# A change to a kernel

A Trainium2 kernel in Tile for eight cores. Each change is traced through the code before it is run; then its result is given, and at the end why.

## The inputs

From the reference program:

~~~python
D_MODEL = 1024
BATCH = 1
SEQ = 1024
DEPTH = 1
D_MIX = D_MODEL
NSA_HEADS = 8
NSA_KV_HEADS = 2
NSA_HEAD_DIM = 64
NSA_WIDTH = NSA_HEADS * NSA_HEAD_DIM
NSA_KV_WIDTH = NSA_KV_HEADS * NSA_HEAD_DIM
CMP_LEN = 32
CMP_STRIDE = 16
CMP_HIDDEN = 2 * NSA_HEAD_DIM
SLC_BLOCK = 64
SLC_TOPN = 16
WINDOW = 512
Q_BLOCK = 128
HG_HEADS = 4
HG_KEY_DIM = 128
HG_VAL_DIM = 128
HG_WIDTH = HG_HEADS * HG_VAL_DIM
HG_CHUNK = 64
ROPE_THETA = 500000.0
ROT_DIM = NSA_HEAD_DIM // 4
D_FF = 4 * D_MODEL
EPS = 1e-6
NEG = -1e30
IN_SPLITS = (NSA_WIDTH, NSA_KV_WIDTH, NSA_KV_WIDTH, NSA_KV_WIDTH, NSA_KV_WIDTH,
             NSA_KV_WIDTH, NSA_KV_WIDTH, NSA_HEADS * 3,
             HG_HEADS * HG_KEY_DIM, HG_HEADS * HG_KEY_DIM, HG_WIDTH, HG_WIDTH)
D_IN = sum(IN_SPLITS)
kernel_name = 'hymba_nsa_hgrn2_block'
_drawn_inputs = setup_float32
def setup_float32(seed: int = 0) -> dict:
    key = jax.random.key(0)
    ks = jax.random.split(key, 18)
    f32 = jnp.float32
    def w(k, shape, fan_in):
        return jax.random.normal(k, shape, f32) * fan_in ** -0.5
    def gain(k, shape):
        return 1.0 + 0.02 * jax.random.normal(k, shape, f32)
    L = DEPTH
    return {
        'x': jax.random.normal(ks[0], (BATCH, SEQ, D_MODEL), f32),
        'attn_norm': gain(ks[1], (L, D_MODEL)),
        'w_in': w(ks[2], (L, D_MODEL, D_IN), D_MODEL),
        'q_norm': gain(ks[3], (L, NSA_HEAD_DIM)),
        'k_norm': gain(ks[4], (L, NSA_HEAD_DIM)),
        'cmp_pe_k': 0.02 * jax.random.normal(ks[5], (L, CMP_LEN, NSA_HEAD_DIM), f32),
        'cmp_w1_k': w(ks[6], (L, CMP_LEN * NSA_HEAD_DIM, CMP_HIDDEN), CMP_LEN * NSA_HEAD_DIM),
        'cmp_w2_k': w(ks[7], (L, CMP_HIDDEN, NSA_HEAD_DIM), CMP_HIDDEN),
        'cmp_pe_v': 0.02 * jax.random.normal(ks[8], (L, CMP_LEN, NSA_HEAD_DIM), f32),
        'cmp_w1_v': w(ks[9], (L, CMP_LEN * NSA_HEAD_DIM, CMP_HIDDEN), CMP_LEN * NSA_HEAD_DIM),
        'cmp_w2_v': w(ks[10], (L, CMP_HIDDEN, NSA_HEAD_DIM), CMP_HIDDEN),
        'nsa_out_norm': gain(ks[11], (L, NSA_WIDTH)),
        'hgrn_lb': 0.5 * jax.random.normal(ks[12], (L + 1, HG_HEADS * HG_KEY_DIM), f32),
        'hgrn_out_norm': gain(ks[13], (L, HG_VAL_DIM)),
        'w_out': w(ks[14], (L, D_MIX, D_MODEL), D_MIX),
        'mlp_norm': gain(ks[15], (L, D_MODEL)),
        'w_mlp_in': w(ks[16], (L, D_MODEL, D_FF), D_MODEL),
        'w_mlp_out': w(ks[17], (L, D_FF, D_MODEL), D_FF),
    }
def setup_float32(seed=0):
    import zlib
    import numpy as np
    out = dict(_drawn_inputs(seed))
    spreads = {}
    factors = {'attn_norm': 3.052,
     'q_norm': 7.249,
     'k_norm': 8.0,
     'cmp_pe_k': 47.903,
     'nsa_out_norm': 36.96,
     'hgrn_out_norm': 7.829,
     'mlp_norm': 11.148,
     'cmp_pe_v': 8.0}
    for name, (base, spread) in spreads.items():
        noise = np.random.default_rng([zlib.crc32(name.encode()), seed]).standard_normal(out[name].shape)
        drawn = base * np.exp(spread * noise) if base else spread * noise
        out[name] = __import__('jax').numpy.asarray(drawn.astype(out[name].dtype))
    for name, factor in factors.items():
        out[name] = (out[name] * factor).astype(out[name].dtype)
    return out
def setup_inputs():
    return {k: jnp.asarray(v).astype(jnp.bfloat16) for k, v in setup_float32(0).items()}
~~~

## The kernel

This version passes the check below. Parts that the changes do not touch are left out, as marked.

~~~python
import numpy as np
import ml_dtypes
import concourse.bass as bass
import concourse.tile as tile
from concourse import mybir
F32 = mybir.dt.float32
F16 = mybir.dt.float16
BF = mybir.dt.bfloat16
U8 = mybir.dt.uint8
ALU = mybir.AluOpType
AF = mybir.ActivationFunctionType
AX = mybir.AxisListType
P = 128
S = 1024
D = 1024
NEG = -1e30
EPS = 1e-6
RG = [list(range(8))]
def input_shard_spec():
    return {}
def _consts():
    i = np.arange(128)
    ident = np.eye(128, dtype=np.float32)
# ... lines 24 to 38 left out
    cc = np.concatenate([c, c], 1).reshape(8, 128, 16).transpose(1, 0, 2).reshape(128, 128)
    ss = np.concatenate([-s, s], 1).reshape(8, 128, 16).transpose(1, 0, 2).reshape(128, 128)
    cf = np.concatenate([cc, ss], 1).astype(np.float32)
    lm = np.zeros((128, 7, 64), np.uint8)
# ... lines 43 to 49 left out
def kernel(tc, ins, outs):
# ... lines 51 to 57 left out
    k.lm_d = nc.inline_tensor(lm_np, name="lm")
# ... lines 59 to 62 left out
    k.cb = pp.tile([P, 640], BF, name="cbt")
    k.ident = pp.tile([P, P], F16, name="ident16")
    k.y_send = pp.tile([P, 8, 256], F16, name="y_send")
    y_recv = pp.tile([P, 8, 256], F16, name="y_recv")
    k.xown = pp.tile([P, D], BF, name="xown")
    k.wout = pp.tile([P, 8, D], BF, name="wout")
    k.w1 = pp.tile([P, 8, 4096], BF, name="w1")
    k.g_attn = pp.tile([P, 8], BF, name="g_attn")
    k.g_attn32 = pp.tile([P, 8], F32, name="g_attn32")
    k.g_mlp = pp.tile([P, 8], BF, name="g_mlp")
    k.g_no = pp.tile([P, 4], BF, name="g_no")
    k.eps = pp.tile([P, 1], F32, name="epst")
# ... lines 75 to 78 left out
    with tc.collective(replica_groups=RG, shared_outs=[y_recv[:]], sems=1) as cc:
        (recv,) = cc.sems
        inc = cc.remote_dma_broadcast_einops(y_recv[:], k.y_send[:], remote_sem=recv, rearrange="R p S f -> S p R f")
        cc.wait_inc(recv, inc, acquire=[y_recv[:]])
    _rows(k, y_recv, outs[0])
    persist.__exit__(None, None, None)
def _load_rows(k):
    nc, ins = k.nc, k.ins
    nc.sync.dma_start(out=k.xown[:], in_=ins["x"][0, bass.ds(k.pid * P, P), :])
    nc.sync.dma_start(out=k.g_mlp[:], in_=ins["mlp_norm"][0].rearrange("(kt p) -> p kt", p=P))
    nc.sync.dma_start(out=k.g_no[:], in_=ins["nsa_out_norm"][0].rearrange("(kt p) -> p kt", p=P))
    nc.sync.dma_start(out=k.wout[:], in_=ins["w_out"][0].rearrange("(kt p) n -> p kt n", p=P))
    w1v = ins["w_mlp_in"][0].rearrange("(kt p) n -> p kt n", p=P)
    for q in range(4):
        nc.sync.dma_start(out=k.w1[:, :, q * 1024:(q + 1) * 1024], in_=w1v[:, :, q * 1024:(q + 1) * 1024])
def _rope(nc, eng, zg, r1, r2, ct, st):
    a, n = zg.shape[1], zg.shape[2]
    eng.tensor_tensor(out=r1, in0=zg[:, :, :, 0:16], in1=ct.unsqueeze(2).to_broadcast([P, a, n, 16]), op=ALU.mult)
    eng.tensor_tensor(out=r2[:, :, :, 0:8], in0=zg[:, :, :, 8:16], in1=st[:, :, 0:8].unsqueeze(2).to_broadcast([P, a, n, 8]), op=ALU.mult)
    eng.tensor_tensor(out=r2[:, :, :, 8:16], in0=zg[:, :, :, 0:8], in1=st[:, :, 8:16].unsqueeze(2).to_broadcast([P, a, n, 8]), op=ALU.mult)
    eng.tensor_tensor(out=zg[:, :, :, 0:16], in0=r1, in1=r2, op=ALU.add)
def _nsa(k):
    tc, nc, ins, wv, ident = k.tc, k.nc, k.ins, k.wv, k.ident
    pid = k.pid % 4
    grp = pid // 2
    with tc.sbuf_pool(name="nsa", bufs=1) as sp, tc.sbuf_pool(name="nsaw", bufs=2) as sw:
        wl = sp.tile([P, 8, 390], BF, name="wl")
        wg = sp.tile([P, 8, 390], F16, name="wg")
        xT = sp.tile([P, 8, S], BF, name="xT")
# ... lines 108 to 115 left out
        cf = sp.tile([P, 256], F32, name="cf_t")
        nc.sync.dma_start(out=k.cb[:], in_=k.cb_d[:])
        nc.sync.dma_start(out=cf[:], in_=k.cf_d[:])
        gqk = sp.tile([P, 2, 64], BF, name="gqk")
# ... lines 120 to 124 left out
        ctab = cf[:, 0:128].rearrange("p (r e) -> p r e", e=16)
        stab = cf[:, 128:256].rearrange("p (r e) -> p r e", e=16)
        ones = sp.tile([P, 1], BF, name="ones1")
        QA = sp.tile([P, 2, 2, S], F16, name="QA")
        TK = sp.tile([P, 2, S], F16, name="TK")
        V3 = sp.tile([P, 8, 2, 65], F16, name="V3")
        gt = sp.tile([P, 8, 4], F32, name="gt")
# ... lines 132 to 141 left out
        gB = sp.tile([P, 4, 64], F16, name="gB")
        nc.vector.tensor_scalar(out=gB[:, 0:2, :], in0=gqk[:, 0:1, :].to_broadcast([P, 2, 64]), scalar1=0.125, scalar2=None, op0=ALU.mult)
        nc.vector.tensor_copy(out=gB[:, 2:4, :], in_=gqk[:, 1:2, :].to_broadcast([P, 2, 64]))
        r8 = sp.tile([P, 8], F32, name="r8")
        e8 = sp.tile([P, 8], F32, name="e8")
        zg_all = sp.tile([P, 8, 4, 64], F16, name="zg_all")
        with tc.psum_pool(name="ps_z", bufs=1) as ps:
            z = [ps.tile([P, 512], F32, name=f"z{rt}") for rt in range(8)]
            for kt in range(8):
                xsq = sw.tile([P, S], BF, tag="xsq", bufs=3)
# ... lines 152 to 158 left out
            for rt in range(8):
# ... lines 160 to 163 left out
                sq = sw.tile([P, 4, 64], F32, tag="sq")
                ss = sw.tile([P, 4], F32, tag="ss")
                rr = sw.tile([P, 4], F32, tag="rr")
# ... lines 167 to 178 left out
                r1 = sw.tile([P, 1, 4, 16], F32, tag="r1")
                r2 = sw.tile([P, 1, 4, 16], F32, tag="r2")
                _rope(nc, nc.gpsimd, zg, r1[:], r2[:], ctab[:, rt:rt + 1, :], stab[:, rt:rt + 1, :])
        with tc.psum_pool(name="ps_a", bufs=2, reuse_waits="tile") as ps:
            for rt in range(8):
                ts = slice(rt * P, (rt + 1) * P)
                pT = ps.tile([64, 4, P], F16, tag="pT", bufs=1)
# ... lines 186 to 189 left out
                O = ps.tile([P, 4, 65], F32, tag="O", bufs=1)
                for b in range(2):
# ... lines 192 to 194 left out
                    nm = sw.tile([P, 3, 2], F32, tag="nm", bufs=4)
                    for ci in range(nch):
# ... lines 197 to 199 left out
                        Sn = ps.tile([P, 2, 512], F32, tag="Sn")
# ... lines 201 to 217 left out
                    for h in range(2):
                        PT = sw.tile([P, 8, P], F16, tag="PT", bufs=3)
                        for c0 in range(0, nb, 4):
                            c1 = min(nb, c0 + 4)
                            ST = ps.tile([P, 4, P], F32, tag="ST")
# ... lines 223 to 231 left out
                eg = sw.tile([P, 4], F32, tag="eg")
                co = sw.tile([P, 4], F32, tag="co")
                om = sw.tile([P, 4, 64], F32, tag="om")
# ... lines 235 to 240 left out
def _hgrn(k):
    tc, nc, ins, wv, ident = k.tc, k.nc, k.ins, k.wv, k.ident
    hd = k.pid % 4
    grp = hd // 2
    with tc.sbuf_pool(name="hg", bufs=1) as sp, tc.sbuf_pool(name="hgw", bufs=2) as sw:
        wls = [sw.tile([P, 8, 262], BF, tag="wl", name=f"wl{j}") for j in range(3)]
        wg = sp.tile([P, 8, 774], F16, name="wgh")
        xT = sp.tile([P, 8, S], BF, name="xTh")
# ... lines 249 to 257 left out
        lbt = sp.tile([P, 2], BF, name="lbt")
        for j in range(2):
            nc.sync.dma_start(out=lbt[:, j:j + 1], in_=ins["hgrn_lb"][j:j + 1, bass.ds(hd * P, P)].rearrange("a p -> p a"))
        go = sp.tile([P, P], BF, name="go")
        nc.sync.dma_start(out=go[:], in_=ins["hgrn_out_norm"][0].partition_broadcast(P))
        nc.sync.dma_start(out=k.cb[:], in_=k.cb_d[:])
        lm = sp.tile([P, 7, 64], U8, name="lm_t")
        nc.sync.dma_start(out=lm[:].rearrange("p a b -> p (a b)"), in_=k.lm_d[:])
        cf = sp.tile([P, 256], F32, name="cf_h")
        nc.sync.dma_start(out=cf[:], in_=k.cf_d[:])
        gqk = sp.tile([P, 2, 64], BF, name="gqkh")
        nc.sync.dma_start(out=gqk[:, 0, :], in_=ins["q_norm"][0].partition_broadcast(P))
        nc.sync.dma_start(out=gqk[:, 1, :], in_=ins["k_norm"][0].partition_broadcast(P))
        w1c = sp.tile([P, 2, 16, 128], BF, name="w1c")
        nc.sync.dma_start(out=w1c[:, 0], in_=ins["cmp_w1_k"][0].rearrange("(j p) n -> p j n", p=P))
        nc.sync.dma_start(out=w1c[:, 1], in_=ins["cmp_w1_v"][0].rearrange("(j p) n -> p j n", p=P))
        w2c = sp.tile([P, 2, 64], BF, name="w2c")
        nc.sync.dma_start(out=w2c[:, 0, :], in_=ins["cmp_w2_k"][0])
        nc.sync.dma_start(out=w2c[:, 1, :], in_=ins["cmp_w2_v"][0])
        pe = sp.tile([P, 2, 16], BF, name="pe")
        nc.sync.dma_start(out=pe[:, 0, :], in_=ins["cmp_pe_k"][0].rearrange("(j a) d -> (a d) j", a=2))
        nc.sync.dma_start(out=pe[:, 1, :], in_=ins["cmp_pe_v"][0].rearrange("(j a) d -> (a d) j", a=2))
        cm = sp.tile([P, 1536], BF, name="cm_t")
# ... lines 281 to 284 left out
        ctab = cf[:, 0:128].rearrange("p (r e) -> p r e", e=16)
        stab = cf[:, 128:256].rearrange("p (r e) -> p r e", e=16)
        mh = sp.tile([P, 64], F32, name="mhalf")
        ones = sp.tile([P, P], BF, name="onesb")
        avg = sp.tile([P, 1], F32, name="avg")
        QC = sp.tile([P, 2, S], F16, name="QC")
        TC = sp.tile([P, 2, S], F16, name="TC")
        kcA = sp.tile([P, P], F16, name="kcA")
        vcA = sp.tile([P, 65], F16, name="vcA")
# ... lines 294 to 308 left out
        gB = sp.tile([P, 3, 64], F16, name="gBh")
        nc.vector.tensor_scalar(out=gB[:, 0:2, :], in0=gqk[:, 0:1, :].to_broadcast([P, 2, 64]), scalar1=0.125, scalar2=None, op0=ALU.mult)
        nc.vector.tensor_copy(out=gB[:, 2:3, :], in_=gqk[:, 1:2, :])
        th = sp.tile([P, 6], F32, name="lbth")
        tot = sp.tile([P, 2048], F16, name="tot")
        Q0 = sp.tile([P, S], F16, name="Q0")
        Qb = sp.tile([P, S], F16, name="Qb")
        K0 = sp.tile([P, S], F16, name="K0")
        Kb = sp.tile([P, S], F16, name="Kb")
        V = sp.tile([P, 8, P], F16, name="V")
        G = sp.tile([P, 8, P], F16, name="G")
        AT = sp.tile([P, 8, P], F16, name="AT")
        rb = sp.tile([P, S], F32, name="rb")
        r8 = sp.tile([P, 8], F32, name="r8h")
        rh8 = sp.tile([P, 8], F32, name="rh8")
        e8 = sp.tile([P, 8], F32, name="e8h")
        gt = sp.tile([P, 8, 6], F32, name="gth")
        vcn = sp.tile([P, 8, 64], F16, name="vcn")
        zg_all = sp.tile([P, 8, 3, 64], F16, name="zgh")
        Pc = sp.tile([P, 2, S], F16, name="Pc")
        ST = sp.tile([P, 9, P], F32, name="St")
        S16 = sp.tile([P, 8, P], F16, name="S16")
        KN = sp.tile([P, 8, P], F16, name="KN")
        tc32 = sp.tile([P, 8], F32, name="tc32")
        ssum = sp.tile([P, 8], F32, name="ssum")
        rr8 = sp.tile([P, 8], F32, name="rrh")
        with tc.psum_pool(name="ps_h", bufs=8) as ps:
            def bank(nm, shape=(P, 512), dt=F32):
                return ps.tile(list(shape), dt, tag="b", name=nm)
            pf = [bank(f"pf{n}") for n in range(2)]
            pq = [bank(f"pq{n}") for n in range(2)]
            pss = [bank(f"pss{n}") for n in range(2)]
            for kt in range(8):
                xsq = sw.tile([P, S], BF, tag="xsq")
# ... lines 343 to 353 left out
            for rt in range(8):
                nc.tensor.matmul(pr[:, rt:rt + 1], rb[:, rt * P:(rt + 1) * P], avg[:], start=True, stop=True)
            nc.vector.tensor_copy(out=r8[:], in_=pr[:])
            nc.vector.tensor_scalar(out=rh8[:], in0=r8[:], scalar1=0.5, scalar2=None, op0=ALU.mult)
            nc.vector.tensor_tensor(out=e8[:], in0=r8[:], in1=r8[:], op=ALU.mult)
            nc.vector.reciprocal(out=e8[:], in_=e8[:])
            nc.vector.tensor_scalar(out=e8[:], in0=e8[:], scalar1=EPS, scalar2=None, op0=ALU.mult)
            nc.vector.tensor_tensor(out=th[:, 0:1], in0=lbt[:, 0:1], in1=lbt[:, 1:2], op=ALU.subtract)
            nc.scalar.activation(out=th[:, 1:2], in_=th[:, 0:1], func=AF.Tanh, scale=0.5)
            nc.vector.tensor_scalar(out=th[:, 2:3], in0=th[:, 1:2], scalar1=-0.25, scalar2=0.25, op0=ALU.mult, op1=ALU.add)
            nc.vector.tensor_scalar(out=th[:, 3:4], in0=th[:, 2:3], scalar1=-1.0, scalar2=1.0, op0=ALU.mult, op1=ALU.add)
            nc.vector.tensor_scalar(out=th[:, 4:5], in0=th[:, 2:3], scalar1=0.5, scalar2=None, op0=ALU.mult)
            nc.vector.tensor_scalar(out=th[:, 5:6], in0=th[:, 2:3], scalar1=-0.5, scalar2=None, op0=ALU.mult)
            for n in range(2):
                sl = slice(n * 512, (n + 1) * 512)
                uf = sw.tile([P, 512], F32, tag="u", bufs=3, name="uf")
# ... lines 370 to 373 left out
                uq = sw.tile([P, 512], F32, tag="u", bufs=3, name="uq")
                t2 = sw.tile([P, 512], F32, tag="u", bufs=3, name="t2")
                nc.vector.tensor_tensor(out=uq[:], in0=pq[n][:], in1=rb[:, sl], op=ALU.mult)
                nc.scalar.activation(out=t2[:], in_=uq[:], func=AF.Tanh, scale=0.5)
                nc.vector.scalar_tensor_tensor(out=Q0[:, sl], in0=t2[:], scalar=1.0, in1=uq[:], op0=ALU.add, op1=ALU.mult)
            nc.gpsimd.tensor_copy(out=Kb[:], in_=K0[:])
            nc.vector.tensor_tensor(out=Qb[:], in0=Q0[:], in1=tot[:, 0:S], op=ALU.mult)
            def vg(rp):
                pv = bank("pv", (P, 2, 256))
                for a in range(2):
                    rt = rp * 2 + a
                    for kt in range(8):
                        nc.tensor.matmul(pv[:, a, :], xT[:, kt, rt * P:(rt + 1) * P], wg[:, kt, 2 * P:4 * P], start=(kt == 0), stop=(kt == 7))
                for a in range(2):
                    rt = rp * 2 + a
                    nc.scalar.activation(out=V[:, rt, :], in_=pv[:, a, 0:P], func=AF.Copy, scale=r8[:, rt:rt + 1])
                    t3 = sw.tile([P, P], F32, tag="t3")
                    nc.scalar.activation(out=t3[:], in_=pv[:, a, P:2 * P], func=AF.Tanh, scale=rh8[:, rt:rt + 1])
                    nc.vector.scalar_tensor_tensor(out=G[:, rt, :], in0=t3[:], scalar=1.0, in1=pv[:, a, P:2 * P], op0=ALU.add, op1=ALU.mult)
                    nc.gpsimd.tensor_tensor(out=G[:, rt, :], in0=G[:, rt, :], in1=go[:], op=ALU.mult)
            def cproj(rt):
                zz = bank("zc")
                for kt in range(8):
                    nc.tensor.matmul(zz[:, 0:262], xT[:, kt, rt * P:(rt + 1) * P], wg[:, kt, 512:774], start=(kt == 0), stop=(kt == 7))
                sq = sw.tile([P, 3, 64], F32, tag="sq")
                ss = sw.tile([P, 3], F32, tag="ss")
                zv = zz[:, 0:192].rearrange("p (a b) -> p a b", a=3)
                zg = zg_all[:, rt:rt + 1]
                nc.scalar.activation(out=sq[:], in_=zv, func=AF.Square)
                nc.vector.tensor_reduce(out=ss[:], in_=sq[:], axis=AX.X, op=ALU.add)
                nc.vector.tensor_scalar(out=ss[:], in0=ss[:], scalar1=1.0 / 64, scalar2=e8[:, rt:rt + 1], op0=ALU.mult, op1=ALU.add)
                nc.gpsimd.tensor_tensor(out=ss[:], in0=ss[:], in1=mh[:, 0:3], op=ALU.pow)
                nc.vector.tensor_tensor(out=zg[:, 0], in0=zv, in1=ss[:].unsqueeze(2).to_broadcast([P, 3, 64]), op=ALU.mult)
                nc.scalar.activation(out=vcn[:, rt, :], in_=zz[:, 192:256], func=AF.Copy, scale=r8[:, rt:rt + 1])
                nc.vector.tensor_scalar(out=gt[:, rt, :], in0=zz[:, 256:262], scalar1=r8[:, rt:rt + 1], scalar2=-80.0, op0=ALU.mult, op1=ALU.max)
                nc.gpsimd.tensor_tensor(out=zg[:, 0], in0=zg[:, 0], in1=gB[:], op=ALU.mult)
                r1 = sw.tile([P, 1, 3, 16], F32, tag="r1")
                r2 = sw.tile([P, 1, 3, 16], F32, tag="r2")
                _rope(nc, nc.gpsimd, zg, r1[:], r2[:], ctab[:, rt:rt + 1, :], stab[:, rt:rt + 1, :])
                ts = slice(rt * P, (rt + 1) * P)
                pT = bank("pTc", (64, 4, P), F16)
                for j in range(3):
                    nc.tensor.transpose(out=pT[:, j, :], in_=zg[:, 0, j, :], identity=ident[:])
                nc.tensor.transpose(out=pT[:, 3, :], in_=vcn[:, rt, :], identity=ident[:])
                nc.vector.tensor_copy(out=QC[0:64, :, ts], in_=pT[:, 0:2, :])
                nc.scalar.copy(out=TC[0:64, :, ts], in_=pT[:, 2:4, :])
            def compress(b):
                pb = bank("pb", (P, 1))
                pk = bank("pk", (P, 63))
                for j in range(16):
                    nc.tensor.matmul(pb[:], w1c[:, b, j, :], pe[:, b, j:j + 1], start=(j == 0), stop=(j == 15))
                for j in range(16):
                    nc.tensor.matmul(pk[:], w1c[:, b, j, :], TC[:, b, 2 * j:2 * j + 16 * 62 + 1:16], start=(j == 0), stop=(j == 15))
                bias = sw.tile([P, 2], F32, tag="bias")
                tht = sw.tile([P, 63], F32, tag="tht")
                zz = sw.tile([P, 63], F32, tag="zzc")
                hdn = sw.tile([P, 63], F16, tag="hdn")
                nc.vector.tensor_copy(out=bias[:, 0:1], in_=pb[:])
                nc.vector.tensor_scalar(out=bias[:, 1:2], in0=pb[:], scalar1=0.5, scalar2=None, op0=ALU.mult)
                nc.scalar.activation(out=tht[:], in_=pk[:], func=AF.Tanh, bias=bias[:, 1:2], scale=0.5)
                nc.vector.tensor_scalar(out=zz[:], in0=pk[:], scalar1=bias[:, 0:1], scalar2=0.5, op0=ALU.add, op1=ALU.mult)
                nc.vector.scalar_tensor_tensor(out=hdn[:], in0=tht[:], scalar=1.0, in1=zz[:], op0=ALU.add, op1=ALU.mult)
                if b == 0:
                    po = bank("poc0", (64, 63))
                    nc.tensor.matmul(po[:], w2c[:, 0, :], hdn[:], start=True, stop=True)
                    nc.vector.tensor_copy(out=kcA[0:64, 0:63], in_=po[:])
                else:
                    po = bank("poc1", (63, 64))
                    nc.tensor.matmul(po[:], hdn[:], w2c[:, 1, :], start=True, stop=True)
                    nc.vector.tensor_copy(out=vcA[0:63, 0:64], in_=po[:])
            def cattn(h):
                Sc = bank("Sc", (P, 8, 64))
                for rt in range(8):
                    nc.tensor.matmul(Sc[:, rt, :], QC[:, h, rt * P:(rt + 1) * P], kcA[:, 0:64], start=(rt == 0), stop=False, skip_group_check=True)
                nc.tensor.matmul(Sc[:].rearrange("p a b -> p (a b)"), identb, mcn, start=False, stop=True, skip_group_check=True)
                nm = sw.tile([P, 8], F32, tag="nmc")
                nc.vector.tensor_reduce(out=nm[:], in_=Sc[:], axis=AX.X, op=ALU.max, negate=True)
                nc.vector.tensor_scalar(out=nm[:], in0=nm[:], scalar1=60000.0, scalar2=None, op0=ALU.min)
                qv = QC[:, h, :].rearrange("p (r c) -> p r c", c=P)
                for half, eng in ((0, nc.vector), (1, nc.gpsimd)):
                    hs = slice(half * 64, half * 64 + 64)
                    eng.tensor_tensor(out=qv[64:128, :, hs], in0=ident[hs, hs].unsqueeze(1).to_broadcast([64, 8, 64]),
                                      in1=nm[hs, :].unsqueeze(2).to_broadcast([64, 8, 64]), op=ALU.mult)
                for n in range(2):
                    Tc = bank("Tc")
                    sl = slice(n * 512, (n + 1) * 512)
                    nc.tensor.matmul(Tc[:], kcA[:], QC[:, h, sl], start=True, stop=False)
                    nc.tensor.matmul(Tc[:], identb, mct[:, sl], start=False, stop=True)
                    nc.scalar.activation(out=Pc[:, h, sl], in_=Tc[:], func=AF.Exp)
            def cout():
                eg = sw.tile([P, 8, 2], F32, tag="egc")
                nc.scalar.activation(out=eg[:], in_=gt[:].rearrange("p r (h b) -> p r h b", b=3)[:, :, :, 0], func=AF.Exp, scale=-1.0)
                for q in range(4):
                    O = bank("Oc", (P, 2, 2, 65))
                    for a in range(2):
                        rt = q * 2 + a
                        for h in range(2):
                            nc.tensor.matmul(O[:, a, h, :], Pc[:, h, rt * P:(rt + 1) * P], vcA[:], start=True, stop=True)
                    co = sw.tile([P, 2, 2], F32, tag="coc")
                    nc.vector.tensor_scalar(out=co[:].unsqueeze(3), in0=O[:, :, :, 64:65], scalar1=1e-30, scalar2=None, op0=ALU.max)
                    nc.vector.scalar_tensor_tensor(out=co[:], in0=eg[:, q * 2:q * 2 + 2, :], scalar=1.0, in1=co[:], op0=ALU.add, op1=ALU.mult)
                    nc.vector.reciprocal(out=co[:], in_=co[:])
                    nc.vector.tensor_tensor(out=k.y_send[:, q * 2:q * 2 + 2, 128:256].rearrange("p a (h d) -> p a h d", h=2),
                                            in0=O[:, :, :, 0:64], in1=co[:].unsqueeze(3).to_broadcast([P, 2, 2, 64]), op=ALU.mult)
            def level(l):
                base = sum(S >> i for i in range(l))
                m = 1 << l
                nseg = S // m
                nbl = nseg // 2
                per = nbl // 8
                ta = tot[:, base:base + nseg].rearrange("p (b two) -> p b two", two=2)
                pl = bank("pl", (P, 8, 64))
                qv = Qb[:].rearrange("p (b two j) -> p b two j", two=2, j=m)
                kv = Kb[:].rearrange("p (b two j) -> p b two j", two=2, j=m)
                for c in range(8):
                    nc.tensor.matmul(pl[:, c, :].rearrange("p (b j) -> p b j", j=m), Kb[:, c * P:(c + 1) * P],
                                     qv[:, c * per:(c + 1) * per, 1, :], start=True, stop=True)
                av = AT[:].rearrange("p c (b two j) -> p c b two j", two=2, j=m)[:, :, :, 1, :]
                mk = lm[:, l, :].rearrange("p (b j) -> p b j", j=m).unsqueeze(1).to_broadcast([P, 8, 64 // m, m])
                nc.vector.copy_predicated(out=av, mask=mk, data=pl[:].rearrange("p c (b j) -> p c b j", j=m))
                nc.vector.tensor_tensor(out=tot[:, base + nseg:base + nseg + nbl], in0=ta[:, :, 0], in1=ta[:, :, 1], op=ALU.mult)
                nc.gpsimd.tensor_tensor(out=kv[:, :, 0, :], in0=kv[:, :, 0, :], in1=ta[:, :, 1:2].to_broadcast([P, nbl, m]), op=ALU.mult)
                nc.vector.tensor_tensor(out=qv[:, :, 1, :], in0=qv[:, :, 1, :], in1=ta[:, :, 0:1].to_broadcast([P, nbl, m]), op=ALU.mult)
            for n in range(2):
                pd = bank("pd", (P, 4, P))
# ... lines 499 to 502 left out
            for l in range(7):
                level(l)
                if l < 4:
                    vg(l)
                cproj(l)
            cproj(7)
            nc.vector.tensor_copy(out=TC[64:128, :, 0:S - 1], in_=TC[0:64, :, 1:S])
            compress(0)
            compress(1)
            nc.vector.tensor_copy(out=tc32[:], in_=tot[:, 2032:2040])
            pk = bank("pkT", (P, 8, P), F16)
            for c in range(8):
                nc.tensor.transpose(out=pk[:, c, :], in_=Kb[:, c * P:(c + 1) * P], identity=ident[:])
            nc.scalar.copy(out=KN[:], in_=pk[:])
            nc.vector.memset(ST[:, 0, :], 0.0)
            nc.gpsimd.memset(S16[:, 0, :], 0.0)
            cattn(0)
            cattn(1)
            _hg_state(k, nc, ps, bank, KN, V, ST, S16, tc32)
            cout()
            for n in range(2):
                po = bank("poh", (P, 4, P))
# ... lines 525 to 528 left out
                sq = sw.tile([P, 4, P], F32, tag="u", bufs=3, name="sqo")
                nsl = slice(n * 4, n * 4 + 4)
                nc.scalar.activation(out=sq[:], in_=po[:], func=AF.Square)
                nc.vector.tensor_reduce(out=ssum[:, nsl], in_=sq[:], axis=AX.X, op=ALU.add)
                nc.scalar.activation(out=rr8[:, nsl], in_=ssum[:, nsl], func=AF.Ln, scale=1.0 / 512, bias=k.eps[:])
                nc.scalar.activation(out=rr8[:, nsl], in_=rr8[:, nsl], func=AF.Exp, scale=-0.5)
                nc.vector.scalar_tensor_tensor(out=rr8[:, nsl], in0=rr8[:, nsl], scalar=0.25, in1=r8[:, nsl], op0=ALU.mult, op1=ALU.mult)
                for c in range(4):
                    cc = n * 4 + c
                    nc.vector.scalar_tensor_tensor(out=k.y_send[:, cc, 0:128], in0=po[:, c, :], scalar=rr8[:, cc:cc + 1], in1=G[:, cc, :], op0=ALU.mult, op1=ALU.mult)
def _hg_state(k, nc, ps, bank, KN, V, ST, S16, tc32):
    pkv = None
    for c in range(8):
        if c % 4 == 0:
            pkv = bank("pkv", (P, 4, P))
            for j in range(4):
                nc.tensor.matmul(pkv[:, j, :], KN[:, c + j, :], V[:, c + j, :], start=True, stop=True)
        nc.vector.scalar_tensor_tensor(out=ST[:, c + 1, :], in0=ST[:, c, :], scalar=tc32[:, c:c + 1], in1=pkv[:, c % 4, :], op0=ALU.mult, op1=ALU.add)
        if c < 7:
            nc.gpsimd.tensor_copy(out=S16[:, c + 1, :], in_=ST[:, c + 1, :])
def _rows(k, y_recv, out):
    tc, nc, ins, ident = k.tc, k.nc, k.ins, k.ident
    identb = k.cb[:, 0:128]
    with tc.sbuf_pool(name="rows", bufs=1, reuse_waits="tile") as rp, tc.psum_pool(name="ps_r", bufs=2) as ps:
        w2 = rp.tile([P, 32, D], BF, name="w2")
        w2v = ins["w_mlp_out"][0].rearrange("(hb p) n -> p hb n", p=P)
        for q in range(4):
            nc.sync.dma_start(out=w2[:, :, q * 256:(q + 1) * 256], in_=w2v[:, :, q * 256:(q + 1) * 256])
        junk = rp.tile([P, D], F16, name="junk_r")
        ss = rp.tile([P, 4], F32, name="ss_r")
        r = rp.tile([P, 4], F32, name="r_r")
        yn = rp.tile([P, 4, P], F16, name="yn")
        yT = rp.tile([P, 8, P], F16, name="yT")
        t1 = rp.tile([P, D], F32, name="t1")
        x1 = rp.tile([P, D], F32, name="x1")
        x1b = rp.tile([P, D], BF, name="x1b")
        h2T = rp.tile([P, 8, P], BF, name="h2T")
        hid = rp.tile([P, 32, P], BF, name="hid")
        fin = rp.tile([P, 4, 256], BF, name="fin")
        allo = rp.tile([P, 4, 8, 256], BF, name="allo")
        pth = ps.tile([P, 4, P], F16, tag="pt")
        for j in range(4):
            nc.tensor.transpose(out=pth[:, j, :], in_=y_recv[:, 4 + j, 0:P], identity=ident[:])
        nc.scalar.copy(out=yT[:, 4:8, :], in_=pth[:])
        nc.vector.tensor_tensor(out=yn[:], in0=y_recv[:, 0:4, 0:P], in1=y_recv[:, 4:8, P:2 * P], op=ALU.add)
        ptn = ps.tile([P, 4, P], F16, tag="pt")
# ... lines 575 to 581 left out
        for part in (1, 0):
            for n in range(2):
                po = ps.tile([P, 512], F32, tag=f"po{part}", name=f"po{part}{n}")
# ... lines 585 to 591 left out
                else:
                    nc.vector.scalar_tensor_tensor(out=x1b[:, sl], in0=po[:], scalar=r[:, 0:1], in1=t1[:, sl], op0=ALU.mult, op1=ALU.add)
                    nc.vector.scalar_tensor_tensor(out=x1[:, sl], in0=po[:], scalar=r[:, 0:1], in1=t1[:, sl], op0=ALU.mult, op1=ALU.add)
                    pt2 = ps.tile([P, 4, P], BF, tag="pt")
# ... lines 596 to 602 left out
        nc.vector.reciprocal(out=r[:, 1:2], in_=ss[:, 3:4])
        for hg in range(8):
            ph = ps.tile([P, 4, P], F32, tag=f"po{hg % 2}", name="ph")
# ... lines 606 to 609 left out
            rl = rp.tile([P, 4, P], F32, tag=f"rl{hg % 2}")
# ... lines 611 to 613 left out
        for n in range(4):
            po = ps.tile([P, 256], F32, tag="pm")
# ... lines 616 to 619 left out
            with tc.collective(replica_groups=RG, shared_outs=[allo[:, n]], sems=1) as cc:
                (recv,) = cc.sems
                inc = cc.remote_dma_broadcast_einops(allo[:, n], fin[:, n, :], remote_sem=recv, repeat="R p f -> S p R f")
                cc.wait_inc(recv, inc, acquire=[allo[:, n]])
            nc.sync.dma_start(out=ov[:, :, sl], in_=allo[:, n])
~~~

## The check

Each version is built for the chip and then run in the instruction-level simulator with its race detector on. The run must end, and the outputs must be finite and agree with the reference within bounds. A version can fail by a data race, a semaphore race, a deadlock, NaN or inf, wrong values, a read of memory that it has not written, or a refusal by the build. The simulator fills memory that was never written with NaN and refuses most reads of bytes that still belong to an earlier tile. Tile gives a tile its slot at its first write; tiles of one tag take their slots in the order in which the code first writes them, while other ready work may be reordered; a deadlock over slots is found when the kernel is built.

## Change 1, to the kernel above

~~~diff
--- before.py
+++ after.py
@@ -101,6 +101,7 @@
     tc, nc, ins, wv, ident = k.tc, k.nc, k.ins, k.wv, k.ident
     pid = k.pid % 4
     grp = pid // 2
+    nc.scalar.preload_act_table_set("natural_log_exp_and_others")
     with tc.sbuf_pool(name="nsa", bufs=1) as sp, tc.sbuf_pool(name="nsaw", bufs=2) as sw:
         wl = sp.tile([P, 8, 390], BF, name="wl")
         wg = sp.tile([P, 8, 390], F16, name="wg")
@@ -242,6 +243,7 @@
     tc, nc, ins, wv, ident = k.tc, k.nc, k.ins, k.wv, k.ident
     hd = k.pid % 4
     grp = hd // 2
+    nc.scalar.preload_act_table_set("natural_log_exp_and_others")
     with tc.sbuf_pool(name="hg", bufs=1) as sp, tc.sbuf_pool(name="hgw", bufs=2) as sw:
         wls = [sw.tile([P, 8, 262], BF, tag="wl", name=f"wl{j}") for j in range(3)]
         wg = sp.tile([P, 8, 774], F16, name="wgh")
@@ -321,9 +323,8 @@
         rb = sp.tile([P, S], F32, name="rb")
         r8 = sp.tile([P, 8], F32, name="r8h")
         rh8 = sp.tile([P, 8], F32, name="rh8")
-        e8 = sp.tile([P, 8], F32, name="e8h")
         gt = sp.tile([P, 8, 6], F32, name="gth")
-        vcn = sp.tile([P, 8, 64], F16, name="vcn")
+        zc = sp.tile([P, 8, 4, 64], F16, name="zc")
         zg_all = sp.tile([P, 8, 3, 64], F16, name="zgh")
         Pc = sp.tile([P, 2, S], F16, name="Pc")
         ST = sp.tile([P, 9, P], F32, name="St")
@@ -332,9 +333,9 @@
         tc32 = sp.tile([P, 8], F32, name="tc32")
         ssum = sp.tile([P, 8], F32, name="ssum")
         rr8 = sp.tile([P, 8], F32, name="rrh")
-        with tc.psum_pool(name="ps_h", bufs=8) as ps:
+        with tc.psum_pool(name="ps_h", bufs=1) as ps:
             def bank(nm, shape=(P, 512), dt=F32):
-                return ps.tile(list(shape), dt, tag="b", name=nm)
+                return ps.tile(list(shape), dt, tag=nm, name=nm)
             pf = [bank(f"pf{n}") for n in range(2)]
             pq = [bank(f"pq{n}") for n in range(2)]
             pss = [bank(f"pss{n}") for n in range(2)]
@@ -355,12 +356,11 @@
                 nc.tensor.matmul(pr[:, rt:rt + 1], rb[:, rt * P:(rt + 1) * P], avg[:], start=True, stop=True)
             nc.vector.tensor_copy(out=r8[:], in_=pr[:])
             nc.vector.tensor_scalar(out=rh8[:], in0=r8[:], scalar1=0.5, scalar2=None, op0=ALU.mult)
-            nc.vector.tensor_tensor(out=e8[:], in0=r8[:], in1=r8[:], op=ALU.mult)
-            nc.vector.reciprocal(out=e8[:], in_=e8[:])
-            nc.vector.tensor_scalar(out=e8[:], in0=e8[:], scalar1=EPS, scalar2=None, op0=ALU.mult)
             nc.vector.tensor_tensor(out=th[:, 0:1], in0=lbt[:, 0:1], in1=lbt[:, 1:2], op=ALU.subtract)
-            nc.scalar.activation(out=th[:, 1:2], in_=th[:, 0:1], func=AF.Tanh, scale=0.5)
-            nc.vector.tensor_scalar(out=th[:, 2:3], in0=th[:, 1:2], scalar1=-0.25, scalar2=0.25, op0=ALU.mult, op1=ALU.add)
+            nc.vector.tensor_scalar(out=th[:, 0:1], in0=th[:, 0:1], scalar1=80.0, scalar2=-80.0, op0=ALU.min, op1=ALU.max)
+            nc.scalar.activation(out=th[:, 1:2], in_=th[:, 0:1], func=AF.Exp)
+            nc.vector.tensor_scalar(out=th[:, 1:2], in0=th[:, 1:2], scalar1=2.0, scalar2=2.0, op0=ALU.mult, op1=ALU.add)
+            nc.vector.reciprocal(out=th[:, 2:3], in_=th[:, 1:2])
             nc.vector.tensor_scalar(out=th[:, 3:4], in0=th[:, 2:3], scalar1=-1.0, scalar2=1.0, op0=ALU.mult, op1=ALU.add)
             nc.vector.tensor_scalar(out=th[:, 4:5], in0=th[:, 2:3], scalar1=0.5, scalar2=None, op0=ALU.mult)
             nc.vector.tensor_scalar(out=th[:, 5:6], in0=th[:, 2:3], scalar1=-0.5, scalar2=None, op0=ALU.mult)
@@ -376,10 +376,15 @@
                 nc.vector.tensor_tensor(out=uq[:], in0=pq[n][:], in1=rb[:, sl], op=ALU.mult)
                 nc.scalar.activation(out=t2[:], in_=uq[:], func=AF.Tanh, scale=0.5)
                 nc.vector.scalar_tensor_tensor(out=Q0[:, sl], in0=t2[:], scalar=1.0, in1=uq[:], op0=ALU.add, op1=ALU.mult)
-            nc.gpsimd.tensor_copy(out=Kb[:], in_=K0[:])
-            nc.vector.tensor_tensor(out=Qb[:], in0=Q0[:], in1=tot[:, 0:S], op=ALU.mult)
+            for n in range(2):
+                sl = slice(n * 512, (n + 1) * 512)
+                nc.gpsimd.tensor_copy(out=Kb[:, sl], in_=K0[:, sl])
+                nc.vector.tensor_tensor(out=Qb[:, sl], in0=Q0[:, sl], in1=tot[:, sl], op=ALU.mult)
+        with tc.psum_pool(name="ps_h2", bufs=2, reuse_waits="tile") as ps:
+            def bank(tag, shape=(P, 512), dt=F32):
+                return ps.tile(list(shape), dt, tag=tag, name=tag)
             def vg(rp):
-                pv = bank("pv", (P, 2, 256))
+                pv = bank("f1", (P, 2, 256))
                 for a in range(2):
                     rt = rp * 2 + a
                     for kt in range(8):
@@ -390,59 +395,60 @@
                     t3 = sw.tile([P, P], F32, tag="t3")
                     nc.scalar.activation(out=t3[:], in_=pv[:, a, P:2 * P], func=AF.Tanh, scale=rh8[:, rt:rt + 1])
                     nc.vector.scalar_tensor_tensor(out=G[:, rt, :], in0=t3[:], scalar=1.0, in1=pv[:, a, P:2 * P], op0=ALU.add, op1=ALU.mult)
-                    nc.gpsimd.tensor_tensor(out=G[:, rt, :], in0=G[:, rt, :], in1=go[:], op=ALU.mult)
             def cproj(rt):
-                zz = bank("zc")
+                zz = bank("f2")
                 for kt in range(8):
                     nc.tensor.matmul(zz[:, 0:262], xT[:, kt, rt * P:(rt + 1) * P], wg[:, kt, 512:774], start=(kt == 0), stop=(kt == 7))
-                sq = sw.tile([P, 3, 64], F32, tag="sq")
-                ss = sw.tile([P, 3], F32, tag="ss")
-                zv = zz[:, 0:192].rearrange("p (a b) -> p a b", a=3)
-                zg = zg_all[:, rt:rt + 1]
-                nc.scalar.activation(out=sq[:], in_=zv, func=AF.Square)
-                nc.vector.tensor_reduce(out=ss[:], in_=sq[:], axis=AX.X, op=ALU.add)
-                nc.vector.tensor_scalar(out=ss[:], in0=ss[:], scalar1=1.0 / 64, scalar2=e8[:, rt:rt + 1], op0=ALU.mult, op1=ALU.add)
-                nc.gpsimd.tensor_tensor(out=ss[:], in0=ss[:], in1=mh[:, 0:3], op=ALU.pow)
-                nc.vector.tensor_tensor(out=zg[:, 0], in0=zv, in1=ss[:].unsqueeze(2).to_broadcast([P, 3, 64]), op=ALU.mult)
-                nc.scalar.activation(out=vcn[:, rt, :], in_=zz[:, 192:256], func=AF.Copy, scale=r8[:, rt:rt + 1])
+                nc.scalar.activation(out=zc[:, rt, :, :], in_=zz[:, 0:256].rearrange("p (a b) -> p a b", a=4), func=AF.Copy, scale=r8[:, rt:rt + 1])
                 nc.vector.tensor_scalar(out=gt[:, rt, :], in0=zz[:, 256:262], scalar1=r8[:, rt:rt + 1], scalar2=-80.0, op0=ALU.mult, op1=ALU.max)
-                nc.gpsimd.tensor_tensor(out=zg[:, 0], in0=zg[:, 0], in1=gB[:], op=ALU.mult)
-                r1 = sw.tile([P, 1, 3, 16], F32, tag="r1")
-                r2 = sw.tile([P, 1, 3, 16], F32, tag="r2")
-                _rope(nc, nc.gpsimd, zg, r1[:], r2[:], ctab[:, rt:rt + 1, :], stab[:, rt:rt + 1, :])
-                ts = slice(rt * P, (rt + 1) * P)
-                pT = bank("pTc", (64, 4, P), F16)
-                for j in range(3):
-                    nc.tensor.transpose(out=pT[:, j, :], in_=zg[:, 0, j, :], identity=ident[:])
-                nc.tensor.transpose(out=pT[:, 3, :], in_=vcn[:, rt, :], identity=ident[:])
-                nc.vector.tensor_copy(out=QC[0:64, :, ts], in_=pT[:, 0:2, :])
-                nc.scalar.copy(out=TC[0:64, :, ts], in_=pT[:, 2:4, :])
+            def cnorm(g):
+                zv = zc[:, g * 4:g * 4 + 4, 0:3, :]
+                zg = zg_all[:, g * 4:g * 4 + 4]
+                sq = sw.tile([P, 4, 3, 64], F32, tag="sq", bufs=1)
+                ss = sw.tile([P, 12], F32, tag="ss")
+                nc.gpsimd.tensor_tensor(out=sq[:], in0=zv, in1=zv, op=ALU.mult)
+                nc.vector.tensor_reduce(out=ss[:].rearrange("p (a b) -> p a b", a=4), in_=sq[:], axis=AX.X, op=ALU.add)
+                nc.gpsimd.tensor_scalar(out=ss[:], in0=ss[:], scalar1=1.0 / 64, scalar2=EPS, op0=ALU.mult, op1=ALU.add)
+                nc.gpsimd.tensor_tensor(out=ss[:], in0=ss[:], in1=mh[:, 0:12], op=ALU.pow)
+                nc.vector.tensor_tensor(out=zg, in0=zv, in1=ss[:].rearrange("p (a b) -> p a b", a=4).unsqueeze(3).to_broadcast([P, 4, 3, 64]), op=ALU.mult)
+                nc.vector.tensor_tensor(out=zg, in0=zg, in1=gB[:].unsqueeze(1).to_broadcast([P, 4, 3, 64]), op=ALU.mult)
+                r1 = sw.tile([P, 4, 3, 16], F32, tag="r1")
+                r2 = sw.tile([P, 4, 3, 16], F32, tag="r2")
+                _rope(nc, nc.gpsimd, zg, r1[:], r2[:], ctab[:, g * 4:g * 4 + 4, :], stab[:, g * 4:g * 4 + 4, :])
+                for rt in range(g * 4, g * 4 + 4):
+                    ts = slice(rt * P, (rt + 1) * P)
+                    pT = bank("f1", (64, 4, P), F16)
+                    for j in range(3):
+                        nc.tensor.transpose(out=pT[:, j, :], in_=zg_all[:, rt, j, :], identity=ident[:])
+                    nc.tensor.transpose(out=pT[:, 3, :], in_=zc[:, rt, 3, :], identity=ident[:])
+                    nc.vector.tensor_copy(out=QC[0:64, :, ts], in_=pT[:, 0:2, :])
+                    nc.scalar.copy(out=TC[0:64, :, ts], in_=pT[:, 2:4, :])
             def compress(b):
-                pb = bank("pb", (P, 1))
-                pk = bank("pk", (P, 63))
+                pb = bank("f2", (P, 64))
                 for j in range(16):
-                    nc.tensor.matmul(pb[:], w1c[:, b, j, :], pe[:, b, j:j + 1], start=(j == 0), stop=(j == 15))
+                    nc.tensor.matmul(pb[:, 63:64], w1c[:, b, j, :], pe[:, b, j:j + 1], start=(j == 0), stop=(j == 15))
+                pk = bank("f2", (P, 63))
                 for j in range(16):
                     nc.tensor.matmul(pk[:], w1c[:, b, j, :], TC[:, b, 2 * j:2 * j + 16 * 62 + 1:16], start=(j == 0), stop=(j == 15))
                 bias = sw.tile([P, 2], F32, tag="bias")
                 tht = sw.tile([P, 63], F32, tag="tht")
                 zz = sw.tile([P, 63], F32, tag="zzc")
                 hdn = sw.tile([P, 63], F16, tag="hdn")
-                nc.vector.tensor_copy(out=bias[:, 0:1], in_=pb[:])
-                nc.vector.tensor_scalar(out=bias[:, 1:2], in0=pb[:], scalar1=0.5, scalar2=None, op0=ALU.mult)
+                nc.vector.tensor_copy(out=bias[:, 0:1], in_=pb[:, 63:64])
+                nc.vector.tensor_scalar(out=bias[:, 1:2], in0=pb[:, 63:64], scalar1=0.5, scalar2=None, op0=ALU.mult)
                 nc.scalar.activation(out=tht[:], in_=pk[:], func=AF.Tanh, bias=bias[:, 1:2], scale=0.5)
                 nc.vector.tensor_scalar(out=zz[:], in0=pk[:], scalar1=bias[:, 0:1], scalar2=0.5, op0=ALU.add, op1=ALU.mult)
                 nc.vector.scalar_tensor_tensor(out=hdn[:], in0=tht[:], scalar=1.0, in1=zz[:], op0=ALU.add, op1=ALU.mult)
                 if b == 0:
-                    po = bank("poc0", (64, 63))
+                    po = bank("f1", (64, 63))
                     nc.tensor.matmul(po[:], w2c[:, 0, :], hdn[:], start=True, stop=True)
                     nc.vector.tensor_copy(out=kcA[0:64, 0:63], in_=po[:])
                 else:
-                    po = bank("poc1", (63, 64))
+                    po = bank("f1", (63, 64))
                     nc.tensor.matmul(po[:], hdn[:], w2c[:, 1, :], start=True, stop=True)
                     nc.vector.tensor_copy(out=vcA[0:63, 0:64], in_=po[:])
             def cattn(h):
-                Sc = bank("Sc", (P, 8, 64))
+                Sc = bank("f2", (P, 8, 64))
                 for rt in range(8):
                     nc.tensor.matmul(Sc[:, rt, :], QC[:, h, rt * P:(rt + 1) * P], kcA[:, 0:64], start=(rt == 0), stop=False, skip_group_check=True)
                 nc.tensor.matmul(Sc[:].rearrange("p a b -> p (a b)"), identb, mcn, start=False, stop=True, skip_group_check=True)
@@ -455,7 +461,7 @@
                     eng.tensor_tensor(out=qv[64:128, :, hs], in0=ident[hs, hs].unsqueeze(1).to_broadcast([64, 8, 64]),
                                       in1=nm[hs, :].unsqueeze(2).to_broadcast([64, 8, 64]), op=ALU.mult)
                 for n in range(2):
-                    Tc = bank("Tc")
+                    Tc = bank("f1")
                     sl = slice(n * 512, (n + 1) * 512)
                     nc.tensor.matmul(Tc[:], kcA[:], QC[:, h, sl], start=True, stop=False)
                     nc.tensor.matmul(Tc[:], identb, mct[:, sl], start=False, stop=True)
@@ -464,7 +470,7 @@
                 eg = sw.tile([P, 8, 2], F32, tag="egc")
                 nc.scalar.activation(out=eg[:], in_=gt[:].rearrange("p r (h b) -> p r h b", b=3)[:, :, :, 0], func=AF.Exp, scale=-1.0)
                 for q in range(4):
-                    O = bank("Oc", (P, 2, 2, 65))
+                    O = bank("f2", (P, 2, 2, 65))
                     for a in range(2):
                         rt = q * 2 + a
                         for h in range(2):
@@ -475,53 +481,69 @@
                     nc.vector.reciprocal(out=co[:], in_=co[:])
                     nc.vector.tensor_tensor(out=k.y_send[:, q * 2:q * 2 + 2, 128:256].rearrange("p a (h d) -> p a h d", h=2),
                                             in0=O[:, :, :, 0:64], in1=co[:].unsqueeze(3).to_broadcast([P, 2, 2, 64]), op=ALU.mult)
-            def level(l):
+            def level(l, n):
                 base = sum(S >> i for i in range(l))
                 m = 1 << l
-                nseg = S // m
+                nseg = S // m // 2
                 nbl = nseg // 2
-                per = nbl // 8
-                ta = tot[:, base:base + nseg].rearrange("p (b two) -> p b two", two=2)
-                pl = bank("pl", (P, 8, 64))
-                qv = Qb[:].rearrange("p (b two j) -> p b two j", two=2, j=m)
-                kv = Kb[:].rearrange("p (b two j) -> p b two j", two=2, j=m)
-                for c in range(8):
-                    nc.tensor.matmul(pl[:, c, :].rearrange("p (b j) -> p b j", j=m), Kb[:, c * P:(c + 1) * P],
+                per = nbl // 4
+                b0 = base + n * nseg
+                b1 = base + 2 * nseg + n * nbl
+                sl = slice(n * 512, (n + 1) * 512)
+                ta = tot[:, b0:b0 + nseg].rearrange("p (b two) -> p b two", two=2)
+                pl = bank("pl", (P, 4, 64))
+                qv = Qb[:, sl].rearrange("p (b two j) -> p b two j", two=2, j=m)
+                kv = Kb[:, sl].rearrange("p (b two j) -> p b two j", two=2, j=m)
+                for c in range(4):
+                    nc.tensor.matmul(pl[:, c, :].rearrange("p (b j) -> p b j", j=m), Kb[:, (n * 4 + c) * P:(n * 4 + c + 1) * P],
                                      qv[:, c * per:(c + 1) * per, 1, :], start=True, stop=True)
-                av = AT[:].rearrange("p c (b two j) -> p c b two j", two=2, j=m)[:, :, :, 1, :]
-                mk = lm[:, l, :].rearrange("p (b j) -> p b j", j=m).unsqueeze(1).to_broadcast([P, 8, 64 // m, m])
+                nc.vector.tensor_tensor(out=qv[:, :, 1, :], in0=qv[:, :, 1, :], in1=ta[:, :, 0:1].to_broadcast([P, nbl, m]), op=ALU.mult)
+                nc.gpsimd.tensor_tensor(out=kv[:, :, 0, :], in0=kv[:, :, 0, :], in1=ta[:, :, 1:2].to_broadcast([P, nbl, m]), op=ALU.mult)
+                nc.vector.tensor_tensor(out=tot[:, b1:b1 + nbl], in0=ta[:, :, 0], in1=ta[:, :, 1], op=ALU.mult)
+                av = AT[:, n * 4:n * 4 + 4, :].rearrange("p c (b two j) -> p c b two j", two=2, j=m)[:, :, :, 1, :]
+                mk = lm[:, l, :].rearrange("p (b j) -> p b j", j=m).unsqueeze(1).to_broadcast([P, 4, 64 // m, m])
                 nc.vector.copy_predicated(out=av, mask=mk, data=pl[:].rearrange("p c (b j) -> p c b j", j=m))
-                nc.vector.tensor_tensor(out=tot[:, base + nseg:base + nseg + nbl], in0=ta[:, :, 0], in1=ta[:, :, 1], op=ALU.mult)
-                nc.gpsimd.tensor_tensor(out=kv[:, :, 0, :], in0=kv[:, :, 0, :], in1=ta[:, :, 1:2].to_broadcast([P, nbl, m]), op=ALU.mult)
-                nc.vector.tensor_tensor(out=qv[:, :, 1, :], in0=qv[:, :, 1, :], in1=ta[:, :, 0:1].to_broadcast([P, nbl, m]), op=ALU.mult)
             for n in range(2):
-                pd = bank("pd", (P, 4, P))
+                pd = bank("pl", (P, 4, P))
                 for c in range(4):
                     cs = slice((n * 4 + c) * P, (n * 4 + c + 1) * P)
                     nc.tensor.matmul(pd[:, c, :], K0[:, cs], Q0[:, cs], start=True, stop=True)
                 nc.vector.tensor_tensor(out=AT[:, n * 4:n * 4 + 4, :], in0=pd[:], in1=ident[:].unsqueeze(1).to_broadcast([P, 4, P]), op=ALU.mult)
             for l in range(7):
-                level(l)
-                if l < 4:
-                    vg(l)
-                cproj(l)
-            cproj(7)
+                for n in range(2):
+                    level(l, n)
+            for rt in range(8):
+                cproj(rt)
+                if rt % 4 == 3:
+                    cnorm(rt // 4)
+            for rp in range(4):
+                vg(rp)
+            nc.gpsimd.tensor_tensor(out=G[:], in0=G[:], in1=go[:].unsqueeze(1).to_broadcast([P, 8, P]), op=ALU.mult)
             nc.vector.tensor_copy(out=TC[64:128, :, 0:S - 1], in_=TC[0:64, :, 1:S])
             compress(0)
             compress(1)
+            cattn(0)
+            cattn(1)
+            cout()
             nc.vector.tensor_copy(out=tc32[:], in_=tot[:, 2032:2040])
-            pk = bank("pkT", (P, 8, P), F16)
-            for c in range(8):
-                nc.tensor.transpose(out=pk[:, c, :], in_=Kb[:, c * P:(c + 1) * P], identity=ident[:])
-            nc.scalar.copy(out=KN[:], in_=pk[:])
+            for n in range(2):
+                pk = bank("f3", (P, 4, P), F16)
+                for c in range(4):
+                    cc = n * 4 + c
+                    nc.tensor.transpose(out=pk[:, c, :], in_=Kb[:, cc * P:(cc + 1) * P], identity=ident[:])
+                nc.scalar.copy(out=KN[:, n * 4:n * 4 + 4, :], in_=pk[:])
             nc.vector.memset(ST[:, 0, :], 0.0)
             nc.gpsimd.memset(S16[:, 0, :], 0.0)
-            cattn(0)
-            cattn(1)
-            _hg_state(k, nc, ps, bank, KN, V, ST, S16, tc32)
-            cout()
+            for c in range(8):
+                if c % 4 == 0:
+                    pkv = bank("f3", (P, 4, P))
+                    for j in range(4):
+                        nc.tensor.matmul(pkv[:, j, :], KN[:, c + j, :], V[:, c + j, :], start=True, stop=True)
+                nc.vector.scalar_tensor_tensor(out=ST[:, c + 1, :], in0=ST[:, c, :], scalar=tc32[:, c:c + 1], in1=pkv[:, c % 4, :], op0=ALU.mult, op1=ALU.add)
+                if c < 7:
+                    nc.gpsimd.tensor_copy(out=S16[:, c + 1, :], in_=ST[:, c + 1, :])
             for n in range(2):
-                po = bank("poh", (P, 4, P))
+                po = bank("f3", (P, 4, P))
                 for c in range(4):
                     cc = n * 4 + c
                     nc.tensor.matmul(po[:, c, :], AT[:, cc, :], V[:, cc, :], start=True, stop=False)
@@ -530,22 +552,12 @@
                 nsl = slice(n * 4, n * 4 + 4)
                 nc.scalar.activation(out=sq[:], in_=po[:], func=AF.Square)
                 nc.vector.tensor_reduce(out=ssum[:, nsl], in_=sq[:], axis=AX.X, op=ALU.add)
-                nc.scalar.activation(out=rr8[:, nsl], in_=ssum[:, nsl], func=AF.Ln, scale=1.0 / 512, bias=k.eps[:])
-                nc.scalar.activation(out=rr8[:, nsl], in_=rr8[:, nsl], func=AF.Exp, scale=-0.5)
+                nc.vector.tensor_scalar(out=ssum[:, nsl], in0=ssum[:, nsl], scalar1=1.0 / 512, scalar2=EPS, op0=ALU.mult, op1=ALU.add)
+                nc.gpsimd.tensor_tensor(out=rr8[:, nsl], in0=ssum[:, nsl], in1=mh[:, 0:4], op=ALU.pow)
                 nc.vector.scalar_tensor_tensor(out=rr8[:, nsl], in0=rr8[:, nsl], scalar=0.25, in1=r8[:, nsl], op0=ALU.mult, op1=ALU.mult)
                 for c in range(4):
                     cc = n * 4 + c
                     nc.vector.scalar_tensor_tensor(out=k.y_send[:, cc, 0:128], in0=po[:, c, :], scalar=rr8[:, cc:cc + 1], in1=G[:, cc, :], op0=ALU.mult, op1=ALU.mult)
-def _hg_state(k, nc, ps, bank, KN, V, ST, S16, tc32):
-    pkv = None
-    for c in range(8):
-        if c % 4 == 0:
-            pkv = bank("pkv", (P, 4, P))
-            for j in range(4):
-                nc.tensor.matmul(pkv[:, j, :], KN[:, c + j, :], V[:, c + j, :], start=True, stop=True)
-        nc.vector.scalar_tensor_tensor(out=ST[:, c + 1, :], in0=ST[:, c, :], scalar=tc32[:, c:c + 1], in1=pkv[:, c % 4, :], op0=ALU.mult, op1=ALU.add)
-        if c < 7:
-            nc.gpsimd.tensor_copy(out=S16[:, c + 1, :], in_=ST[:, c + 1, :])
 def _rows(k, y_recv, out):
     tc, nc, ins, ident = k.tc, k.nc, k.ins, k.ident
     identb = k.cb[:, 0:128]
@@ -553,7 +565,12 @@
         w2 = rp.tile([P, 32, D], BF, name="w2")
         w2v = ins["w_mlp_out"][0].rearrange("(hb p) n -> p hb n", p=P)
         for q in range(4):
-            nc.sync.dma_start(out=w2[:, :, q * 256:(q + 1) * 256], in_=w2v[:, :, q * 256:(q + 1) * 256])
+            for a in range(4):
+                nc.gpsimd.tensor_copy(out=w2[0:1, a * 8, q * 256:q * 256 + 1], in_=y_recv[0:1, 0, 0:1])
+        for q in range(4):
+            for a in range(4):
+                nc.sync.dma_start(out=w2[:, a * 8:a * 8 + 8, q * 256:(q + 1) * 256], in_=w2v[:, a * 8:a * 8 + 8, q * 256:(q + 1) * 256])
+        nc.scalar.preload_act_table_set("natural_log_exp_and_others")
         junk = rp.tile([P, D], F16, name="junk_r")
         ss = rp.tile([P, 4], F32, name="ss_r")
         r = rp.tile([P, 4], F32, name="r_r")
~~~

### Trace

1. Hunks in order.
 - `_nsa`, `_hgrn`: an added `preload_act_table_set` on ScalarE.
 - `_hgrn` tiles: `e8` removed; `vcn` (8×64 F16) replaced by `zc` (8×4×64 F16).
 - `ps_h`: bufs=1, one tag per name.
 - Lower bound: Tanh replaced by clamp, Exp, reciprocal.
 - `Kb`, `Qb` made in halves; `ps_h` ends there and `ps_h2` opens (bufs=2, tags f1, f2, pl, f3).
 - `cproj` loses its norm; `cnorm(g)` takes four row tiles, with larger `sq`, `ss`, `r1`, `r2`.
 - `compress`, `cattn`, `cout`: tags f1, f2; `pb` becomes (P,64), column 63.
 - `level(l, n)`: per half. State code inlined; `KN` in halves.
 - Output norm: Ln/Exp replaced by pow.
 - `_rows`: 16 one-element GpSimd writes into `w2`, 16 DMAs, one preload.

2. Does the preload name a set without a needed function? `_hgrn` still uses `AF.Tanh`. The Trainium skill's ScalarE page says the back end puts a load before every activation that needs one, so a wrong preload costs time. The skill does not say what the builder's preload call checks; this is left open.

3. Lower bound. Old value with d = lb0−lb1: 0.25−0.25·tanh(d/2) = 0.5/(1+e^d). New value: 1/(2+2e^d). They are equal. The clamp at 80 gives e^80 ≈ 5.5e34, finite in fp32. Columns 3 to 5 use the same expressions. Closed.

4. PSUM counts. `ps_h`: pf0, pf1, pq0, pq1, pss0, pss1 and `pr`, which is made in left-out lines: seven printed names, seven banks of eight. `ps_h2`: four tags × 2 = eight banks. The largest shapes, (P,4,P) and (P,2,256) F32, are 512 × 4 = 2048 bytes, one bank. `ps_h` closes before `ps_h2` opens. These fit.

5. Slot order. f2 goes to cproj 0..7, then pb0, pk0, pb1, pk1, Sc0, Sc1, four O. f1 goes to pT 0..3, pT 4..7, four pv, two po, four Tc. Could `compress(0)` hold both f2 slots and need a third? It needs only `pb` and `pk`; its output `po` is f1. `pb1` waits for pb0's readers, the two `bias` instructions, which need nothing later. For f3: pk, pk, pkv, pkv, po, po, each drained by its own readers. No slot cycle appears.

6. Does `pb` column 63 read unwritten bytes? The matmul writes `pb[:, 63:64]` and both bias reads take exactly that column. `pk` is another tile in another bank, so its start flag does not clear `pb`. Closed.

7. `level` indices. l=0, n=0: base 0, nseg 512, nbl 256, per 64; b0=0, b1=1024. n=1: b0=512, b1=1280. l=3: base 1792, m=8, nseg 64, nbl 32, per 8; for n=1 b0=1856, b1=1952. l=6: base 2016, m=64, nseg 8, nbl 4, per 1; b1=2032 and 2036, four each. `tc32` reads 2032:2040, all written. The product into `tot` reads only `ta`, so moving it behind the Q and K updates changes nothing; the matmuls still precede the writes to `qv` and `kv`, which Tile orders as write after read.

8. `cnorm` arithmetic. Old: zv·(mean zv² + EPS/r²)^−½. New: zc = r·z, then zc·(mean zc² + EPS)^−½, which is equal. Does `mh[:, 0:12]` exceed what is written? `mh` is 64 wide and its fill is in left-out lines; it served 0:3 before. The name and width allow 12, but the fill cannot be seen. GpSimd operands here (`zv`, `ss`, `mh`) are all SBUF. `gB.unsqueeze(1)` gives [P,4,3,64] and `ctab[:, g*4:g*4+4]` gives a=4, n=3 in `_rope`; shapes agree. The V half, `zc[:, rt, 3, :]`, is written by the same four-wide Copy.

9. Output norm: `ssum/512+EPS` to the power in `mh`, width 4 for `nsl` of 4. If `mh` is −0.5, this equals exp(−0.5·ln). `G` is multiplied by `go` once over the whole tile after the four vg calls. `TC[64:128]` is copied after cnorm(1). `S16`, `KN` and `V` are written before their reads.

10. `_rows`: the 16 GpSimd copies read `y_recv` element 0 after `wait_inc(recv, inc, acquire=[y_recv[:]])`. Each marks the first element of the region its DMA then overwrites, so Tile orders the DMA behind it. The DMAs cover hb 0..31 in eights and all four column quarters. Closed.

11. SBUF space during `_hgrn`, bytes per partition, small tiles rounded to 32.
 - Persistent: cb 1280, ident 256, y_send 4096, y_recv 4096, xown 2048, wout 16384, w1 65536, five small 160. Total 93856.
 - `hg` first part: wgh 12384, xTh 16384, lbt 32, go 256, lm 448, cf 1024, gqk 256, w1c 8192, w2c 256, pe 64, cm 3072, mh 256, ones 256, avg 32, QC 4096, TC 4096, kcA 256, vcA 160. Total 51520.
 - `hg` second part: gB 384, th 32, tot 4096, Q0/Qb/K0/Kb 8192, V/G/AT 6144, rb 4096, r8 and rh8 64, gt 192, zc 4096, zgh 3072, Pc 4096, St 4608, S16 2048, KN 2048, three small 96. Total 43264.
 - `hgw`: wl 2×4192=8384, xsq 4096, u 6144, t3 1024, sq 3072, ss 128, r1 1536, r2 1536, bias 64, tht 512, zzc 512, hdn 256, nmc 64, egc 128, coc 64. Total 27520.
 - Sum: 93856 + 51520 + 43264 + 27520 = 216160.

12. The Trainium skill's SBUF page gives 224 KiB active less 16 KiB of descriptor scratch, about 208 KiB = 212992 bytes. The sum is 3168 above that. Does the same count reject the passing code? There zc is 1024 (vcn), sq 1536, ss 64, r1 and r2 768 together, and e8 adds 32: 216160 − 3072 − 1536 − 64 − 2304 + 32 = 209216, which is 3776 under. The limit therefore falls between the two versions. Left-out tiles can only raise the new sum. `sp` and `sw` are both open throughout, with the persistent pool, so no printed scope lets these bytes overlap.

13. Weighing. Indices, PSUM banks, slot order and algebra close. The SBUF sum does not: the growth of `zc`, `sq`, `r1` and `r2` takes it past 208 KiB, and this would be met at build time, on every schedule and before anything runs. The remaining doubt is how exactly the builder counts its limit and the tags of a pool. The forecast is that the build refuses the kernel for lack of SBUF space.

Verdict before the run: the build refuses it (chance of passing: 27 in 100).

### Result

The version was refused by the build.

~~~text
ValueError: Not enough space for pool "hgw" with 26.875 kb per partition, max_allocated=0 in MemoryType.SB. There was 23.625 kb per partition left
Pool allocated at kernel.py:277
~~~

## Trying a fix

Steps 11 and 12 found it: step 11's 27520 bytes for `hgw` are the message's 26.875 kb, against 23.625 kb left. The repair must free 3.25 kb; normalizing `zc` in place drops `zg_all`, and `r1` and `r2` need one buffer each.

~~~diff
--- before.py
+++ after.py
@@ -326,5 +326,4 @@
         gt = sp.tile([P, 8, 6], F32, name="gth")
         zc = sp.tile([P, 8, 4, 64], F16, name="zc")
-        zg_all = sp.tile([P, 8, 3, 64], F16, name="zgh")
         Pc = sp.tile([P, 2, S], F16, name="Pc")
         ST = sp.tile([P, 9, P], F32, name="St")
@@ -404,5 +403,5 @@
             def cnorm(g):
                 zv = zc[:, g * 4:g * 4 + 4, 0:3, :]
-                zg = zg_all[:, g * 4:g * 4 + 4]
+                zg = zv
                 sq = sw.tile([P, 4, 3, 64], F32, tag="sq", bufs=1)
                 ss = sw.tile([P, 12], F32, tag="ss")
@@ -413,6 +412,6 @@
                 nc.vector.tensor_tensor(out=zg, in0=zv, in1=ss[:].rearrange("p (a b) -> p a b", a=4).unsqueeze(3).to_broadcast([P, 4, 3, 64]), op=ALU.mult)
                 nc.vector.tensor_tensor(out=zg, in0=zg, in1=gB[:].unsqueeze(1).to_broadcast([P, 4, 3, 64]), op=ALU.mult)
-                r1 = sw.tile([P, 4, 3, 16], F32, tag="r1")
-                r2 = sw.tile([P, 4, 3, 16], F32, tag="r2")
+                r1 = sw.tile([P, 4, 3, 16], F32, tag="r1", bufs=1)
+                r2 = sw.tile([P, 4, 3, 16], F32, tag="r2", bufs=1)
                 _rope(nc, nc.gpsimd, zg, r1[:], r2[:], ctab[:, g * 4:g * 4 + 4, :], stab[:, g * 4:g * 4 + 4, :])
                 for rt in range(g * 4, g * 4 + 4):
@@ -420,5 +419,5 @@
                     pT = bank("f1", (64, 4, P), F16)
                     for j in range(3):
-                        nc.tensor.transpose(out=pT[:, j, :], in_=zg_all[:, rt, j, :], identity=ident[:])
+                        nc.tensor.transpose(out=pT[:, j, :], in_=zc[:, rt, j, :], identity=ident[:])
                     nc.tensor.transpose(out=pT[:, 3, :], in_=zc[:, rt, 3, :], identity=ident[:])
                     nc.vector.tensor_copy(out=QC[0:64, :, ts], in_=pT[:, 0:2, :])
~~~

Dropping `zg_all` leaves 26.625 kb for `hgw`, which shrinks to 25.375 kb, so 1.25 kb remains. The square reads `zc` before the product overwrites it, element on element, and Tile orders both. The second `cnorm` waits for the first rope to release `r1` and `r2`, and that rope needs nothing of the second `cnorm`, so no slot cycle arises. The main risk is a second fault hidden behind the build's refusal, such as a left-out fill of `mh` or a PSUM count. Chance of passing: 78 in 100.

The patched version passed the check.

The pass confirms that freeing 4608 bytes, 3072 of them in `hg` and 1536 in `hgw`, is enough and that the in-place products give right values. The patch cures the fault for the check; it was not run on a chip. It gives up the second slot of `r1` and `r2`, so the second `cnorm` cannot write them before the first rope is done. No run tested either saving alone.

## Why change 1 failed

The rule is that pools open at the same time share the bytes of a partition, so the pool placed last gets only what the others leave. It comes from the message, and the SBUF page of the Trainium skill agrees to within 160 bytes. About 3616 spare bytes protected the kernel before the change; its net growth of 6944 is 3328 more than that.

On a chip. The build refuses this version, so no program exists and nothing reaches a chip.

The trace in hindsight. Steps 11 and 12 decided it, and their printed sums hold. The message puts the free space 160 bytes below 212992 less 188640, the bytes of the printed tiles outside the pool. The result settles step 13's doubt about how the builder counts the tags, and about the limit to within those 160 bytes. The refusal says nothing on step 2 about the preload, or on steps 8 and 9, which rested on the unseen fill of `mh`; the patched version keeps those lines, so its pass bears out steps 8 and 9 and shows, on the point that step 2 left open, that the build accepts the preload.

To carry over. When a change batches per-tile work, multiply every enlarged tile by its tag's `bufs` and add up, in bytes, all pools open at the same time, against about 208 KiB per partition.
